# A change to a kernel

A Trainium2 kernel in raw Bass. Each change is traced through the code before it is run; then its result is given, and at the end why.

## The inputs

From the reference program:

~~~python
D_MODEL = 1024
BATCH = 1
SEQ = 256
DEPTH = 2
Q_BLOCK = 128
NEG_INF = -1e30
FORCE_SEL = 1e9
EPS = 1e-6
NSA_HEADS = 8
NSA_KV_GROUPS = 2
NSA_HPG = NSA_HEADS // NSA_KV_GROUPS
NSA_HEAD_DIM = 64
CMP_LEN = 32
CMP_STRIDE = 16
CMP_RATIO = CMP_LEN // CMP_STRIDE
CMP_HIDDEN = 128
SLC_BLOCK = 64
SLC_RATIO = SLC_BLOCK // CMP_STRIDE
SLC_TOPK = 16
SLC_LOCAL = 2
WINDOW = 512
MLA_HEADS = 8
MLA_Q_RANK = 256
MLA_KV_RANK = 128
MLA_NOPE_DIM = 64
MLA_ROPE_DIM = 32
MLA_QK_DIM = MLA_NOPE_DIM + MLA_ROPE_DIM
MLA_V_DIM = 64
ROPE_THETA = 10000.0
FOX_HEADS = 8
FOX_HEAD_DIM = 64
REL_BUCKETS = 32
REL_MAX_DIST = 128
N_BRANCHES = 3
N_GROUPS = 4
EXPERTS_PER_GROUP = 8
N_EXPERTS = N_GROUPS * EXPERTS_PER_GROUP
TOP_K_IN_GROUP = 2
EXPERT_DIM = 256
MOE_CHUNK = 128
NSA_Q_W = NSA_HEADS * NSA_HEAD_DIM
NSA_KV_W = 3 * 2 * NSA_KV_GROUPS * NSA_HEAD_DIM
NSA_G_W = 3 * NSA_HEADS
FOX_QKV_W = 3 * FOX_HEADS * FOX_HEAD_DIM
MERGE_W = N_BRANCHES * D_MODEL
D_IN = sum(IN_SPLITS)
~~~

The reference program's inputs, by name, type and shape:

~~~text
x: float32 [1, 256, 1024]
positions: int32 [1, 256]
rel_bias: float32 [32, 8]
norm_attn: float32 [2, 1024]
w_in: float32 [2, 1024, 6336]
b_merge: float32 [2, 3072]
cmp_pe: float32 [2, 32, 64]
cmp_k_w1: float32 [2, 2048, 128]
cmp_k_b1: float32 [2, 128]
cmp_k_w2: float32 [2, 128, 64]
cmp_v_w1: float32 [2, 2048, 128]
cmp_v_b1: float32 [2, 128]
cmp_v_w2: float32 [2, 128, 64]
mla_q_norm: float32 [2, 256]
mla_kv_norm: float32 [2, 128]
mla_w_uq: float32 [2, 256, 768]
mla_w_uk: float32 [2, 128, 512]
mla_w_uv: float32 [2, 128, 512]
fox_b_f: float32 [2, 8]
w_o_nsa: float32 [2, 512, 1024]
w_o_mla: float32 [2, 512, 1024]
w_o_fox: float32 [2, 512, 1024]
w_out: float32 [2, 1024, 1024]
norm_ffn: float32 [2, 1024]
moe_w_grp: float32 [2, 1024, 4]
moe_b_grp: float32 [2, 4]
moe_w_router: float32 [2, 1024, 32]
moe_b_router: float32 [2, 32]
moe_w_gate: float32 [2, 32, 1024, 256]
moe_w_up: float32 [2, 32, 1024, 256]
moe_w_down: float32 [2, 32, 256, 1024]
norm_final: float32 [1024]
~~~

## The kernel

This version passes the check below. Parts that the changes do not touch are left out, as marked.

~~~python
from contextlib import ExitStack
import numpy as np
import concourse.bass as bass
from concourse import mybir
from concourse.alu_op_type import AluOpType as ALU
F32 = mybir.dt.float32
I32 = mybir.dt.int32
U32 = mybir.dt.uint32
ACT = mybir.ActivationFunctionType
AX = mybir.AxisListType
ENG = mybir.EngineType
P = 128
D = 1024
T = 256
NT = T // P
DEPTH = 2
KD = D // P
EPS = 1e-6
BIG = 1e30
H = 8
DH = 64
NQ = H * DH
QK = 96
ROPE = 32
HALF = ROPE // 2
CMP = 16
NCMP = T // CMP - 1
HID = 128
# ... lines 29 to 41 stand in the diff
C_FQ, C_FK, C_FV, C_FF, C_MG = 1720, 2232, 2744, 3256, 3264
M_CQ, M_CKV, M_KR, M_FF, M_W = 24, 280, 408, 440, 448
L_MPA, L_MPB, L_NQ, L_KC, L_KS, L_KW, L_FQ, L_FK, L_FV, L_UQ, L_MRG, L_OUT = 0, 1, 2, 4, 5, 6, 7, 9, 11, 13, 14, 32
K_ID, K_TRI, K_ONES, K_STRICT, K_IOTA, K_HM, K_OK, K_MASK, K_INV, K_GRP, K_W = (
    0, 128, 256, 384, 512, 576, 584, 616, 872, 888, 920)
OH_W = 384
def shape_constants():
    p = np.arange(P)[:, None]
    j = np.arange(P)[None, :]
    c = np.zeros((P, K_W), np.float32)
    c[:, K_ID:K_ID + P] = p == j
    c[:, K_TRI:K_TRI + P] = j >= p
    c[:, K_ONES:K_ONES + P] = 1
    c[:, K_STRICT:K_STRICT + P] = j > p
    c[:, K_IOTA:K_IOTA + CAP] = np.arange(CAP)
    c[:, K_HM:K_HM + H] = (p // 16) == np.arange(H)[None, :]
    n = np.arange(16)[None, :]
    for t in range(NT):
        c[:, K_OK + 16 * t:K_OK + 16 * t + 16] = (t * P + p - (n * CMP + 31) >= 0) & (n < NCMP)
    c[:, K_MASK:K_MASK + T] = np.where(P + p - np.arange(T)[None, :] >= 0, 0, -8 * BIG)
    c[:, K_INV:K_INV + HALF] = np.float32(10000.0) ** (-np.arange(HALF, dtype=np.float32) / HALF)
    c[:, K_GRP:K_GRP + NE] = np.arange(NE) // (NE // NG)
    def onehot(dist, masked):
        n = np.maximum(dist, 0)
        ratio = np.log(np.maximum(n, 1).astype(np.float32) / np.float32(16)) / np.float32(np.log(8.0))
# ... lines 67 to 96 left out
def program(nc, A, out, ctx):
# ... lines 98 to 101 left out
    bank = [ctx.enter_context(nc.psum_tensor(f"bank{i}", [P, 512], F32)) for i in range(8)]
    ring = sb("ring", [P, SLOTS, SLOT])
    x = sb("x_res", [P, NT, D])
# ... lines 105 to 112 left out
    def region(at, *dims):
        n = int(np.prod(dims))
        assert at + n <= AW, (at, n)
        v = arena[:, at:at + n]
        if len(dims) == 2:
            v = v.rearrange("p (a b) -> p a b", b=dims[1])
        if len(dims) == 3:
            v = v.rearrange("p (a b c) -> p a b c", b=dims[1], c=dims[2])
        if len(dims) == 4:
            v = v.rearrange("p (a b c d) -> p a b c d", b=dims[1], c=dims[2], d=dims[3])
        return v
# ... lines 124 to 132 left out
    hT = region(0, KD, T)
    hA = region(2048, NT, D)
    mqT = region(2048, H, T)
    mixT = region(2048, KD, T)
# ... lines 137 to 145 left out
    bias8 = region(13184, H, T)
    cqT = region(13184, 2, T)
    ckvT = region(13696, T)
    prob = region(15232, 2, 2, 384)
    probT = region(16768, 2, 2, 384)
    cw1v = region(15232, 16, HID)
    vcbd = region(17280, H, DH)
    pc = region(17792, NT, P)
    pcT = region(18048, NT, P)
    of_ = region(18304, NT, NQ)
    om_ = region(19328, NT, NQ)
    on_ = region(20352, NT, NQ)
    qtm = region(18304, NT, H * QK)
    uv = region(19840, NQ)
    oT = region(21376, 3, 4, T)
    cw1k = region(20352, 16, HID)
    kcp = region(23424, 2, 3, P)
    hvr = region(24192, P)
    stage_b = region(24192, P)
    stage_pe = region(24320, P)
    cmpt = region(17280, 5, 64)
    bias0 = region(21376, H, P)
    krt = region(17792, 4, NT * HALF)
    qrt = region(2048, 4, NT * H * HALF)
    mexp = region(15232, 4, T)
# ... lines 171 to 178 stand in the diff
    hid = region(18944, 3, F)
    hidT = region(19712, 2, P)
    accsb = region(19968, KD, T)
    ovw = region(4096, 3, SLOT)
    ovS = region(10240, NT, CAP)
    ovW = region(10368, NT, CAP)
    ovT = region(10496, T)
    wrt = region(22016, KD, NG + NE)
    g_att = tiny(0, KD)
    g_ffn = tiny(8, KD)
    g_q = tiny(16, 2)
    g_kv = tiny(18, 1)
    b1 = tiny(20, 2)
    nbm = tiny(22, 24)
    bf = tiny(46, H)
    w2k = tiny(54, 2, DH)
    w2v = tiny(182, DH)
    ss = tiny(246, 8)
    rstd = tiny(254, 8)
    rexp = tiny(680, 8)
    ng = tiny(270, NT, 24)
    mx = tiny(318, 64)
    sm = tiny(382, 64)
    coef = tiny(446, 64)
    hidc = tiny(510, 2, 32)
# ... lines 204 to 206 left out
    rb = tiny(20, NG + NE)
    lg = tiny(56, NT, NG + NE)
# ... lines 209 to 212 left out
    el = tiny(270, NT, NE)
    rw = tiny(334, 16)
    oh = tiny(350, 2, NE)
    Msel = tiny(414, NT, NE)
    Wsel = tiny(478, NT, NE)
    Rk = tiny(542, NT, NE)
    cnt = tiny(606, NE)
# ... lines 220 to 222 left out
    landed = [sem(f"landed{i}") for i in range(SLOTS)]
# ... lines 224 to 227 left out
    def csem(name):
        first[name] = sem(name)
        return first[name]
# ... lines 231 to 295 left out
    s_oTa = csem("outT_read_by_scalar")
    s_mg = csem("merge_psum")
    s_mge = csem("merge_exp")
    s_mgd = csem("merge_read")
    s_op = csem("out_projected")
    s_ope = csem("out_added")
    s_wr = csem("router_w_loaded")
    s_lg = csem("logits_psum")
    s_rx = csem("router_exp_wanted")
    s_rxe = csem("router_exp")
    s_sel = csem("selected")
    s_rk = csem("ranks_psum")
    s_S = csem("selection_ready")
    s_sw = csem("weighted_selection")
    s_st = csem("selectionT_psum")
    s_std = csem("selectionT_read_by_vector")
    s_sta = csem("selectionT_read_by_scalar")
    s_yz = csem("zeros_ready")
    s_xg = csem("gathered_psum")
    s_xge = csem("gathered_read")
    s_gu = csem("gate_up_psum")
    s_ge = csem("gate_exp")
    s_hd = csem("expert_hidden")
    s_hdt = csem("expert_hiddenT_psum")
    s_hde = csem("expert_hiddenT_ready")
# ... lines 321 to 327 stand in the diff
    s_fin = csem("sumT_psum")
    s_fine = csem("sum_added")
    s_ow = csem("overflow_w_loaded")
    s_o = [csem(f"overflow_{n}") for n in
           ("selected", "gathered", "gathered_read", "gate_up", "gate_exp", "hidden", "hiddenT",
            "hiddenT_read", "out", "out_read", "steps", "weightT", "weightT_read", "summed")]
    nums = [s.num for s in first.values()]
    assert nums == list(range(nums[0], nums[-1] + 1)), nums
    layer_sems = range(nums[0], nums[-1] + 1)
    ALL = [ENG.DVE, ENG.Activation, ENG.PE, ENG.Pool, ENG.SP]
    def w_in_cols(layer, c0, n):
        return A["w_in"][layer].rearrange("(p k) c -> p k c", k=KD)[:, :, c0:c0 + n]
    def slot_cols(n, w):
        return ring[:, n % SLOTS, 0:KD * w].rearrange("p (k c) -> p k c", k=KD)
    def attention_load(sp, layer, n):
        done = landed[n % SLOTS]
        def whole(src, w=256):
            sp.dma_start(slot_cols(n, w), src).then_inc(done, 16)
        if n == L_MPA:
            whole(w_in_cols(layer, C_G, 256))
        elif n == L_MPB:
            sp.dma_start(slot_cols(n, 192)[:, :, 0:184], w_in_cols(layer, C_G + 256, 184)).then_inc(done, 16)
            sp.dma_start(slot_cols(n, 192)[:, :, 184:192], w_in_cols(layer, C_FF, 8)).then_inc(s_mpb, 16)
        elif n in (L_NQ, L_NQ + 1):
            whole(w_in_cols(layer, C_NQ + 256 * (n - L_NQ), 256))
        elif n in (L_KC, L_KS, L_KW):
            whole(w_in_cols(layer, {L_KC: C_KC, L_KS: C_KS, L_KW: C_KW}[n], 256))
        elif n < L_UQ:
            b = {0: C_FQ, 1: C_FK, 2: C_FV}[(n - L_FQ) // 2]
            whole(w_in_cols(layer, b + 256 * ((n - L_FQ) % 2), 256))
        elif n == L_UQ:
            sp.dma_start(ring[:, n % SLOTS, 0:1536],
                         A["mla_w_uq"][layer].rearrange("(p j) c -> p (j c)", j=2)).then_inc(done, 16)
            sp.dma_start(ring[:, n % SLOTS, 1536:2048], A["mla_w_uk"][layer]).then_inc(s_uk, 16)
        elif n < L_OUT:
            half, i = divmod(n - L_MRG, 9)
            if i < 3:
                w = A[("w_o_nsa", "w_o_mla", "w_o_fox")[i]][layer].rearrange("(c p) n -> p c n", c=4)
                sp.dma_start(ring[:, n % SLOTS, :].rearrange("p (c n) -> p c n", c=4),
                             w[:, :, 512 * half:512 * half + 512]).then_inc(done, 16)
            else:
                q, b = divmod(i - 3, 3)
                whole(w_in_cols(layer, C_MG + b * D + 512 * half + 256 * q, 256))
        else:
            i = n - L_OUT
            whole(A["w_out"][layer].rearrange("(k p) n -> p k n", k=KD)[:, :, 256 * i:256 * i + 256])
    def expert_load(sp, layer, e, i, slot, done):
        if i < 2:
            src = A["moe_w_gate" if i == 0 else "moe_w_up"][layer, e].rearrange("(p k) f -> p (k f)", k=KD)
# ... lines 377 to 383 stand in the diff
    ang = region(8192, 6, NT * HALF)
    u_ld = sem("setup_loaded")
    u_ms = sem("setup_mask_row")
    u_pe = sem("setup_psum")
    u_cp = sem("setup_copied")
    u_tb = sem("table_stored")
    u_ch = sem("setup_steps")
    u_sn = sem("setup_angles")
    with nc.Block() as block:
        @block.sync
        def _(sp):
            sp.dma_start(cst[:, :], A["shape_c"]).then_inc(u_ld, 16)
            sp.dma_start(ohs, A["shape_oh"]).then_inc(u_ld, 16)
            sp.dma_start(small[0:32, 0:H], A["rel_bias"]).then_inc(u_ld, 16)
            sp.dma_start(x[:, :, :], A["x"][0].rearrange("(t p) d -> p t d", p=P)).then_inc(u_ld, 16)
            for t in range(NT):
                sp.dma_start(pos_i[:, t:t + 1], A["positions"][0, t * P:(t + 1) * P].rearrange("(p o) -> p o", o=1))\
                  .then_inc(u_ld, 16)
            for n in range(SLOTS):
                attention_load(sp, 0, n)
            sp.wait_ge(u_cp, 1)
            sp.dma_start(table, tabs.unsqueeze(1).broadcast_to([H, P, OH_W])).then_inc(u_tb, 16)
            sp.wait_ge(u_tb, 16)
        @block.gpsimd
        def _(pool):
# ... lines 409 to 427 left out
        def _(dve):
# ... lines 429 to 447 left out
            for i, quarter in enumerate((0.25, 0.0)):
# ... lines 449 to 470 left out
    def norm_pool(pool, g, use):
        pool.wait_ge(s_ss, NT * (use + 1))
        g(pool.tensor_scalar(ss[:, 2:4], ss[:, 0:2], 1.0 / D, EPS, ALU.mult, ALU.add))
# ... lines 474 to 479 left out
    def norm_tensor(pe, use):
        pe.wait_ge(s_h, NT * (use + 1))
        for r in range(4):
            for j in range(2):
                for t in range(NT):
                    last = pe.transpose(bank[r][:, j * T + t * P:j * T + t * P + P],
                                        hA[:, t, 2 * r + j::KD], ident)
# ... lines 487 to 508 left out
    with nc.Fori(0, DEPTH) as layer:
        def ring_wait(eng, n):
            eng.wait_ge(landed[n % SLOTS], (layer * TURNS + (n // SLOTS + 1)) * 16)
        with nc.Block() as block:
            @block.sync
            def _(sp):
                small_loads = [
                    (g_att, A["norm_attn"][layer].rearrange("(p k) -> p k", k=KD)),
                    (g_ffn, A["norm_ffn"][layer].rearrange("(p k) -> p k", k=KD)),
                    (g_q, A["mla_q_norm"][layer].rearrange("(p k) -> p k", k=2)),
                    (g_kv, A["mla_kv_norm"][layer].rearrange("(p k) -> p k", k=1)),
                    (b1[:, 0:1], A["cmp_k_b1"][layer].rearrange("(p k) -> p k", k=1)),
                    (b1[:, 1:2], A["cmp_v_b1"][layer].rearrange("(p k) -> p k", k=1)),
                    (bf, A["fox_b_f"][layer].partition_broadcast(P)),
                    (stage_b[0:24, :], A["b_merge"][layer].rearrange("(c p) -> c p", p=P)),
                    (stage_pe[0:16, :], A["cmp_pe"][layer].rearrange("(m a) d -> m (a d)", a=2)),
                ]
                for dst, src in small_loads:
                    sp.dma_start(dst, src).then_inc(s_small, 16)
                sp.dma_start(cw1k, A["cmp_k_w1"][layer].rearrange("(m p) h -> p m h", p=P), max_dma_last_dim=512).then_inc(s_cw1, 16)
                sp.dma_start(cw1v, A["cmp_v_w1"][layer].rearrange("(m p) h -> p m h", p=P), max_dma_last_dim=512).then_inc(s_cw1, 16)
                for i in range(2):
                    sp.dma_start(w2k[:, i, :], A["cmp_k_w2"][layer]).then_inc(s_cw2, 16)
                sp.dma_start(w2v, A["cmp_v_w2"][layer]).then_inc(s_cw2, 16)
                sp.dma_start(uv, A["mla_w_uv"][layer]).then_inc(s_uv, 16)
                for n in range(SLOTS, ATT_LOADS + SLOTS):
                    m = n - SLOTS
                    if m < L_UQ:
                        sp.wait_ge(s_proj, m + 1)
                    elif m == L_UQ:
                        sp.wait_ge(s_mq, 4)
                        sp.wait_ge(s_mk, 4)
                    elif m < L_OUT:
                        sp.wait_ge(s_mg, 12 * ((m - L_MRG) // 9 + 1))
                    else:
                        sp.wait_ge(s_op, m - L_OUT + 1)
# ... lines 545 to 552 stand in the diff
                        sp.dma_start(bias8, bass.AP(table.tensor, P - 1, [[OH_W - 1, P], [P * OH_W, H], [1, T]]))\
                          .then_inc(s_bias, 16)
            @block.gpsimd
            def _(pool):
                g = Chain(pool, s_gch)
                pool.memset(kcp[:, :, 2, :], 0.0).then_inc(s_pz, 1)
                pool.wait_ge(s_pz, 1)
                norm_pool(pool, g, 0)
                pool.wait_ge(s_rstd, 1)
                pool.wait_ge(s_lss, 4)
                g(pool.tensor_scalar(ss[:, 2:4], ss[:, 4:6], 1.0 / 256, EPS, ALU.mult, ALU.add))
                g.sync()
                g(pool.tensor_scalar(ss[:, 0:2], ss[:, 6:8], 1.0 / P, EPS, ALU.mult, ALU.add))
                g.sync()
                pool.tensor_tensor(rstd[:, 2:4], ss[:, 2:4], rexp[:, 0:2], ALU.pow).then_inc(s_lrstd, 1)
                pool.wait_ge(s_lrstd, 1)
                pool.tensor_tensor(rstd[:, 4:6], ss[:, 0:2], rexp[:, 0:2], ALU.pow).then_inc(s_lrstd, 1)
            @block.tensor
            def _(pe):
                pe.wait_ge(s_small, 9 * 16)
                pe.transpose(bank[4][:, 0:24], stage_b[0:24, :], ident[0:24, 0:24])
                pe.transpose(bank[4][:, 32:48], stage_pe[0:16, :], ident[0:16, 0:16]).then_inc(s_prep, 1)
                norm_tensor(pe, 0)
                pe.wait_ge(s_hTd, 2)
                pe.wait_ge(s_hTa, 2)
                def columns(dst, weight):
                    for k in range(KD):
                        last = pe.matmul(dst, weight(k), hT[:, k, :], start=(k == 0), stop=(k == KD - 1))
                    return last
                def rows(dst, t, weight):
                    for k in range(KD):
                        last = pe.matmul(dst, hT[:, k, t * P:(t + 1) * P], weight(k),
                                         start=(k == 0), stop=(k == KD - 1))
# ... lines 586 to 609 left out
                for kv, w in enumerate((cw1k, cw1v)):
# ... lines 611 to 634 left out
                uq = ring[:, L_UQ % SLOTS, 0:1536].rearrange("p (j c) -> p j c", j=2)
                for i in range(4):
                    t, hf = divmod(i, 2)
# ... lines 638 to 642 left out
                for i in range(4):
                    if i >= 2:
                        pe.wait_ge(s_mke, i - 1)
                    for a in range(2):
                        h = 2 * i + a
                        last = pe.matmul(bank[5 + i % 2][0:DH, a * T:(a + 1) * T],
                                         ring[:, L_UQ % SLOTS, 1536 + DH * h:1536 + DH * h + DH], ckvT,
# ... lines 650 to 694 left out
                def operands(u):
                    br, c = divmod(u, 4)
# ... lines 697 to 761 left out
                for q in range(24):
                    m, b = divmod(q, 3)
# ... lines 764 to 772 left out
                    wo = ring[:, lo % SLOTS, :].rearrange("p (c n) -> p c n", c=4)
# ... lines 774 to 779 left out
                for i in range(4):
                    ring_wait(pe, L_OUT + i)
                    w = slot_cols(L_OUT + i, 256)
                    for t in range(NT):
                        for k in range(KD):
                            last = pe.matmul(bank[4 + i][:, t * T:(t + 1) * T], mixT[:, k, t * P:(t + 1) * P],
                                             w[:, k, :], start=(k == 0), stop=(k == KD - 1))
                    last.then_inc(s_op, 1)
            @block.scalar
            def _(act):
# ... lines 790 to 863 left out
                for q in range(24):
                    m, b = divmod(q, 3)
# ... lines 866 to 868 left out
                    act.activation(mexp[:, q % 4, :], bank[q % 4][:, 0:T], ACT.Exp, scale=-1.0,
                                   bias=nbm[:, b * KD + m:b * KD + m + 1]).then_inc(s_mge, 1)
            @block.vector
            def _(dve):
# ... lines 873 to 902 left out
                for i, (a, b) in enumerate(((k1, cos), (k2, sin), (k1, sin), (k2, cos))):
# ... lines 904 to 967 left out
                for i in range(4):
                    t, hf = divmod(i, 2)
# ... lines 970 to 974 left out
                for i, (lo, tr) in enumerate(((DH, 0), (DH + HALF, 1), (DH, 1), (DH + HALF, 0))):
# ... lines 976 to 1028 left out
                def shifted(u):
                    br, c = divmod(u, 4)
# ... lines 1031 to 1056 left out
                def read_out(g):
                    br, gg = divmod(g, 2)
# ... lines 1059 to 1094 left out
                for q in range(24):
                    m, b = divmod(q, 3)
                    e = mexp[:, q % 4, :]
                    dve.wait_ge(s_mge, q + 1)
                    s(dve.tensor_scalar(e, e, 1.0, None, ALU.add))
                    s.sync()
                    s(dve.reciprocal(e, e))
                    s.sync()
                    if b == 0:
                        dve.tensor_tensor(mixT[:, m, :], e, bank[q % 4][:, T:2 * T], ALU.mult).then_inc(s_mgd, 1)
                    else:
                        s(dve.tensor_tensor(mtmp[:, q % 2, :], e, bank[q % 4][:, T:2 * T], ALU.mult))
                        s.sync()
                        dve.wait_ge(s_mgd, q)
                        dve.tensor_tensor(mixT[:, m, :], mixT[:, m, :], mtmp[:, q % 2, :], ALU.add).then_inc(s_mgd, 1)
                for i in range(4):
                    dve.wait_ge(s_op, i + 1)
                    xi = x[:, :, 256 * i:256 * i + 256]
                    dve.tensor_tensor(xi, xi, two(bank[4 + i]), ALU.add)
        with nc.Block() as block:
            def got(eng, j, slot):
                eng.wait_ge(landed[slot], (layer * TURNS + j + (ATT_LOADS // SLOTS + 1)) * 16)
            @block.sync
            def _(sp):
                sp.dma_start(wrt[:, :, 0:NG], A["moe_w_grp"][layer].rearrange("(p k) g -> p k g", k=KD)).then_inc(s_wr, 16)
# ... lines 1120 to 1147 stand in the diff
                pool.memset(ysb, 0.0).then_inc(s_yz, 1)
            @block.tensor
            def _(pe):
                pe.wait_ge(s_yz, 1)
                norm_tensor(pe, 1)
                pe.wait_ge(s_hTd, 4)
                pe.wait_ge(s_hTa, 4)
                pe.wait_ge(s_wr, 64)
                for t in range(NT):
                    for k in range(KD):
                        last = pe.matmul(bank[4][:, t * 64:t * 64 + NG + NE], hT[:, k, t * P:(t + 1) * P], wrt[:, k, :],
                                         start=(k == 0), stop=(k == KD - 1))
                last.then_inc(s_lg, 1)
                zeros = ysb[:, 0, :].bitcast(mybir.dt.bfloat16)
                for b in range(4):
                    pe.matmul(bank[b][:, :], zeros[:, 0:P], zeros[:, 0:512], start=True, stop=False,
                              skip_group_check=True)
                pe.wait_ge(s_sel, 1)
                strict, ones = cst[:, K_STRICT:K_STRICT + P], cst[:, K_ONES:K_ONES + P]
                pe.matmul(bank[5][:, 0:NE], strict, Msel[:, 0, :], start=True, stop=True)
                pe.matmul(bank[5][:, NE:2 * NE], ones, Msel[:, 0, :], start=True, stop=False)
                pe.matmul(bank[5][:, NE:2 * NE], strict, Msel[:, 1, :], start=False, stop=True)
                pe.matmul(bank[5][:, 2 * NE:3 * NE], ones, Msel[:, 0, :], start=True, stop=False)
                pe.matmul(bank[5][:, 2 * NE:3 * NE], ones, Msel[:, 1, :], start=False, stop=True).then_inc(s_rk, 1)
                def gather(sel):
                    for half in range(2):
                        b = bank[7 - half]
                        for a in range(4):
                            for t in range(NT):
                                last = pe.matmul(b[:, a * P:(a + 1) * P], h2[:, t, 4 * half + a::KD], sel(t),
                                                 start=(t == 0), stop=(t == NT - 1))
# ... lines 1179 to 1210 stand in the diff
                        last.then_inc(s_gu, 1)
                        pe.wait_ge(s_ye, j * 4 + 2 * q)
                        gather(lambda t: Ssel[:, t, j * 2 + (q + 1), :])
                        pe.wait_ge(s_hd, j * 2 + (q + 1))
                        for a in range(2):
                            last = pe.transpose(bank[4][:, a * P:(a + 1) * P], hid[:, 2, a::2], ident)
                        last.then_inc(s_hdt, 1)
# ... lines 1218 to 1235 stand in the diff
                    for r in range(2):
                        for a in range(4):
                            last = pe.transpose(bank[4 + 2 * t + r][:, a * P:(a + 1) * P],
                                                accsb[:, 4 * r + a, t * P:(t + 1) * P], ident)
                        last.then_inc(s_fin, 1)
            @block.scalar
            def _(act):
                norm_scalar(act)
                norm_read_scalar(act, g_ffn, 1)
                act.wait_ge(s_rx, 1)
# ... lines 1246 to 1258 stand in the diff
                        act.activation(hid[:, 0, :], bank[4][:, 0:F], ACT.Exp, scale=-1.0).then_inc(s_ge, 1)
                        act.wait_ge(s_scat, j * 2 + q)
                        for n in range(2):
                            act.wait_ge(s_y, j * 4 + (2 * q + n + 1))
                            act.activation(ysb[:, q, 512 * n:512 * n + 512], bank[5 + n][:, :], ACT.Copy)\
                               .then_inc(s_ye, 1)
                act.wait_ge(s_acc, 1)
                for b in (2, 3):
                    act.activation(accsb[:, 2 * b:2 * b + 2, :], bank[b][:, :].rearrange("p (a t) -> p a t", a=2), ACT.Copy)\
                       .then_inc(s_aca, 1)
            @block.vector
            def _(dve):
                s = Chain(dve, s_dc2)
                norm_vector(dve, 1)
                norm_read_vector(dve, g_ffn, 1)
                s(dve.memset(lgp[:, :, NG:], -3e38))
                dve.wait_ge(s_wr, 64)
                dve.wait_ge(s_lg, 1)
                s(dve.tensor_tensor(lg, bank[4][:, 0:128].rearrange("p (t c) -> p t c", t=NT)[:, :, 0:NG + NE],
                                    rb.unsqueeze(1).broadcast_to([P, NT, NG + NE]), ALU.add))
                s.sync()
                s(dve.tensor_copy(lgp[:, :, 0:NG], lg[:, :, 0:NG]))
                s.sync()
                for t in range(NT):
                    s(dve.max(t8[:, t, :], lgp[:, t, :]))
# ... lines 1284 to 1294 left out
                for t in range(NT):
                    s(dve.tensor_scalar(el[:, t, :], cst[:, K_GRP:K_GRP + NE], gf[:, t:t + 1], -BIG,
# ... lines 1297 to 1320 left out
                s.sync()
                s(dve.tensor_tensor(rw[:, 10:12], rw[:, 8:10], rw[:, 4:6], ALU.mult))
                for t in range(NT):
                    for a in range(2):
                        s(dve.tensor_scalar(oh[:, a, :], cst[:, K_IOTA:K_IOTA + NE], gf[:, 2 + 2 * t + a:3 + 2 * t + a],
                                            None, ALU.is_equal))
                    s.sync()
                    s(dve.tensor_tensor(Msel[:, t, :], oh[:, 0, :], oh[:, 1, :], ALU.add))
                    s(dve.tensor_scalar(Wsel[:, t, :], oh[:, 0, :], rw[:, 8 + t:9 + t], None, ALU.mult))
                    s.sync()
                    last = dve.scalar_tensor_tensor(out=Wsel[:, t, :], in0=oh[:, 1, :], scalar=rw[:, 10 + t:11 + t],
                                                    in1=Wsel[:, t, :], op0=ALU.mult, op1=ALU.add)
                    if t == 0:
                        s(last)
                        s.sync()
                last.then_inc(s_sel, 1)
                dve.wait_ge(s_sel, 1)
                dve.wait_ge(s_rk, 1)
                s(dve.tensor_scalar(Rk, bank[5][:, 0:2 * NE].rearrange("p (t e) -> p t e", t=NT), 1.0, None, ALU.add))
                s.sync()
                s(dve.tensor_tensor(Rk, Rk, Msel, ALU.mult))
                s.sync()
                s(dve.tensor_scalar(Rk, Rk, -1.0, None, ALU.add))
                s(dve.tensor_reduce(cmax[:, 0:1], bank[5][:, 2 * NE:3 * NE], AX.X, ALU.max))
                s.sync()
# ... lines 1346 to 1352 stand in the diff
                    dve.tensor_tensor(XT[:, q, 4 * half:4 * half + 4, :], bank[7 - half][:, :].rearrange("p (a c) -> p a c", a=4),
                                      bc(g_ffn[:, 4 * half:4 * half + 4], [P, 4, P]), ALU.mult).then_inc(s_xge, 1)
# ... lines 1355 to 1372 stand in the diff
                        dve.wait_ge(s_ge, j * 2 + (q + 1))
                        s2(dve.tensor_scalar(hid[:, 0, :], hid[:, 0, :], 1.0, None, ALU.add))
                        s2.sync()
                        s2(dve.reciprocal(hid[:, 1, :], hid[:, 0, :]))
                        s2.sync()
                        s2(dve.tensor_tensor(hid[:, 1, :], hid[:, 1, :], bank[4][:, 0:F], ALU.mult))
                        s2.sync()
                        dve.wait_ge(s_hdt, j * 2 + q)
                        dve.tensor_tensor(hid[:, 2, :], hid[:, 1, :], bank[4][:, F:2 * F], ALU.mult).then_inc(s_hd, 1)
                        for half in range(2):
                            dve.wait_ge(s_xg, j * 4 + (2 * q + 3 + half))
                            gathered(half, 1 - q)
                        dve.wait_ge(s_hdt, j * 2 + (q + 1))
                        dve.wait_ge(s_y, j * 4 + 2 * q)
                        dve.tensor_copy(hidT, bank[4][:, 0:2 * P].rearrange("p (a c) -> p a c", a=2)).then_inc(s_hde, 1)
                dve.wait_ge(s_acc, 1)
                for b in (0, 1):
                    dve.tensor_copy(accsb[:, 2 * b:2 * b + 2, :], bank[b][:, :].rearrange("p (a t) -> p a t", a=2))\
                       .then_inc(s_acd, 1)
                for i in range(4):
                    t, r = divmod(i, 2)
                    dve.wait_ge(s_fin, i + 1)
                    xi = x[:, t, 512 * r:512 * r + 512]
                    dve.tensor_tensor(xi, xi, bank[4 + i][:, :], ALU.add)
        over = nc.values_load(ovf[0:1, 0:1], min_val=0, max_val=1)
        with nc.If(over > 0):
            (o_sel, o_xg, o_xge, o_gu, o_ge, o_hd, o_hdt, o_hde, o_y, o_ye, o_st, o_wt, o_wte, o_sum) = s_o
            over_sems = range(s_ow.num, s_o[-1].num + 1)
            XO = XT[:, 0, :, 0:CAP]
            with nc.Fori(1, PASSES):
                with nc.Block() as block:
                    @block.vector
                    def _(dve):
                        dve.tensor_scalar(Rk, Rk, -float(CAP), None, ALU.add)
                with nc.Fori(0, NE) as ex:
                    with nc.Block() as block:
                        @block.sync
                        def _(sp):
                            for i in range(3):
                                expert_load(sp, layer, ex, i, ovw[:, i, :], s_ow)
                        @block.vector
                        def _(dve):
                            s = Chain(dve, o_st)
                            for t in range(NT):
                                s(dve.tensor_scalar(ovS[:, t, :], cst[:, K_IOTA:K_IOTA + CAP], Rk[:, t, bass.ds(ex, 1)],
                                                    None, ALU.is_equal))
                            s.sync()
                            for t in range(NT):
# ... lines 1421 to 1427 stand in the diff
                            dve.wait_ge(o_ge, 1)
                            s(dve.tensor_scalar(hid[0:CAP, 0, :], hid[0:CAP, 0, :], 1.0, None, ALU.add))
                            s.sync()
                            s(dve.reciprocal(hid[0:CAP, 1, :], hid[0:CAP, 0, :]))
                            s.sync()
                            s(dve.tensor_tensor(hid[0:CAP, 1, :], hid[0:CAP, 1, :], bank[1][0:CAP, 0:F], ALU.mult))
                            s.sync()
                            dve.tensor_tensor(hid[0:CAP, 2, :], hid[0:CAP, 1, :], bank[1][0:CAP, F:2 * F],
                                              ALU.mult).then_inc(o_hd, 1)
                            dve.wait_ge(o_hdt, 1)
                            dve.tensor_copy(hidT[:, :, 0:CAP], bank[2][:, 0:2 * CAP].rearrange("p (a c) -> p a c", a=2))\
                               .then_inc(o_hde, 1)
                            for i in range(4):
                                t, n = divmod(i, 2)
                                dve.wait_ge(o_sum, i + 1)
                                xi = x[:, t, 512 * n:512 * n + 512]
                                dve.tensor_tensor(xi, xi, bank[(6, 7, 0, 1)[i]][:, :], ALU.add)
                        @block.scalar
                        def _(act):
                            act.wait_ge(o_gu, 1)
                            act.activation(hid[0:CAP, 0, :], bank[1][0:CAP, 0:F], ACT.Exp, scale=-1.0).then_inc(o_ge, 1)
                            for n in range(2):
                                act.wait_ge(o_y, n + 1)
                                act.activation(ysb[0:CAP, 0, 512 * n:512 * n + 512], bank[3 + n][0:CAP, :], ACT.Copy)\
                                   .then_inc(o_ye, 1)
                        @block.tensor
                        def _(pe):
                            pe.wait_ge(o_sel, 2)
                            for k in range(KD):
                                for t in range(NT):
                                    last = pe.matmul(bank[0][:, k * CAP:(k + 1) * CAP], h2[:, t, k::KD], ovS[:, t, :],
                                                     start=(t == 0), stop=(t == NT - 1))
                            last.then_inc(o_xg, 1)
                            for t in range(NT):
                                last = pe.transpose(bank[5][0:CAP, t * P:(t + 1) * P], ovW[:, t, :], ident)
# ... lines 1463 to 1465 left out
                            for k in range(KD):
                                last = pe.matmul(bank[1][0:CAP, :].rearrange("p (a f) -> p a f", a=2), XO[:, k, :],
                                                 ovw[:, 0:2, k * F:(k + 1) * F], start=(k == 0), stop=(k == KD - 1))
                            last.then_inc(o_gu, 1)
                            pe.wait_ge(o_hd, 1)
                            for a in range(2):
                                last = pe.transpose(bank[2][:, a * CAP:(a + 1) * CAP], hid[0:CAP, 2, a::2],
                                                    ident[0:CAP, 0:CAP])
                            last.then_inc(o_hdt, 1)
                            pe.wait_ge(o_hde, 1)
                            for n in range(2):
                                for a in range(2):
                                    last = pe.matmul(bank[3 + n][0:CAP, :], hidT[:, a, 0:CAP],
                                                     ovw[:, 2, a * D + 512 * n:a * D + 512 * n + 512],
# ... lines 1480 to 1483 left out
                            for i in range(4):
                                t, n = divmod(i, 2)
                                pe.matmul(bank[(6, 7, 0, 1)[i]][:, :], ovT[0:CAP, t * P:(t + 1) * P],
                                          ysb[0:CAP, 0, 512 * n:512 * n + 512], start=True, stop=True).then_inc(o_sum, 1)
                    nc.multi_engine_barrier(ALL, sems_to_clear=over_sems)
        nc.multi_engine_barrier(ALL, sems_to_clear=layer_sems)
    gfin = region(4096, D)
# ... lines 1491 to 1495 left out
    with nc.Block() as block:
# ... lines 1497 to 1508 left out
        def _(pool):
            g = Chain(pool, f_st)
            pool.wait_ge(f_ss, NT)
            g(pool.tensor_scalar(ss[:, 2:4], ss[:, 0:2], 1.0 / D, EPS, ALU.mult, ALU.add))
# ... lines 1513 to 1525 left out
def kernel(**inputs):
# ... lines 1527 to 1535 left out
    out = nc.dram_tensor("out_0", (1, T, D), F32, kind="ExternalOutput").ap()
# ... lines 1537 to 1539 left out
~~~

## The check

Each version is built for the chip and then run in the instruction-level simulator with its race detector on. The run must end, and the outputs must be finite and agree with the reference within bounds. A version can fail by a data race, a semaphore race, a deadlock, NaN or inf, wrong values, a read of memory that it has not written, or a refusal by the build. The simulator fills memory that was never written with NaN and refuses most reads of bytes that still belong to an earlier tile. The race detector takes semaphore waits and drains, with what follows from them, as order. Queue order serves between TensorE's matmuls and transposes, except in the row-tile case below; on another engine it does not order a compute instruction's write after an earlier compute instruction's read, whatever the distance. It also counts as data races, when nothing orders them, two engines on one PSUM bank and 32-partition quadrant, reads included; two matmuls from different row tiles of one tiling mode into one bank and quadrant; and two Pool instructions in which different Q7 cores both read or both write the same 16 partitions, the cores being counted from each operand's start partition. A wait on an engine's compute instruction covers its earlier compute instructions. Most reads of SBUF or PSUM bytes last written under another tensor's name are refused, padding included.

## Change 1, to the kernel above

~~~diff
--- before.py
+++ after.py
@@ -29,13 +29,13 @@
 NE = 32
 NG = 4
 F = 256
-CAP = 64
-NPAIR = NE // 2
+CAP = 32
+NGRP = NE // 4
 PASSES = T // CAP
 SLOTS = 12
 SLOT = 2048
 ATT_LOADS = 36
-LOADS = ATT_LOADS + 6 * NPAIR
+LOADS = ATT_LOADS + 12 * NGRP
 TURNS = LOADS // SLOTS
 assert LOADS % SLOTS == 0 and ATT_LOADS % SLOTS == 0
 C_NQ, C_KC, C_KS, C_KW, C_G = 0, 512, 768, 1024, 1280
@@ -171,8 +171,8 @@
     mtmp = region(16768, 2, T)
     otmp = region(22400, 512)
     h2 = region(2048, NT, D)
-    Ssel = region(4096, NT, NPAIR + 1, P)
-    STw = region(8448, NPAIR + 1, T)
+    Ssel = region(4096, NT, NGRP + 1, P)
+    STw = region(8448, NGRP + 1, T)
     Sw = region(12800, NE, CAP)
     XT = region(14848, 2, KD, P)
     ysb = region(16896, 2, D)
@@ -321,7 +321,7 @@
     s_y = csem("expert_out_psum")
     s_ye = csem("expert_out_read")
     s_dc2 = csem("vector_loop_steps")
-    s_scat = csem("pair_scattered")
+    s_scat = csem("group_scattered")
     s_acc = csem("experts_summed")
     s_acd = csem("sum_read_by_vector")
     s_aca = csem("sum_read_by_scalar")
@@ -377,7 +377,7 @@
         else:
             src = A["moe_w_down"][layer, e].rearrange("(p j) n -> p (j n)", j=2)
         sp.dma_start(slot, src).then_inc(done, 16)
-    PAIR = [(0, 0), (0, 1), (1, 0), (1, 1), (0, 2), (1, 2)]
+    GROUP = [(e, m) for e in range(4) for m in (0, 1)] + [(e, 2) for e in range(4)]
     ohs = arena[0:33, 0:OH_W + NT * 16 * P]
     rbe = small[0:33, 0:H]
     tabs = small[0:H, 16:16 + OH_W]
@@ -545,8 +545,8 @@
                     if n < ATT_LOADS:
                         attention_load(sp, layer, n)
                     else:
-                        q, i = divmod(n - ATT_LOADS, 6)
-                        expert_load(sp, layer, 2 * q + PAIR[i][0], PAIR[i][1], ring[:, n % SLOTS, :],
+                        i = n - ATT_LOADS
+                        expert_load(sp, layer, GROUP[i][0], GROUP[i][1], ring[:, n % SLOTS, :],
                                     landed[n % SLOTS])
                     if m == L_UQ:
                         sp.wait_ge(s_max, 4)
@@ -1120,28 +1120,26 @@
                 sp.dma_start(wrt[:, :, NG:], A["moe_w_router"][layer].rearrange("(p k) g -> p k g", k=KD)).then_inc(s_wr, 16)
                 sp.dma_start(rb[:, 0:NG], A["moe_b_grp"][layer].partition_broadcast(P)).then_inc(s_wr, 16)
                 sp.dma_start(rb[:, NG:], A["moe_b_router"][layer].partition_broadcast(P)).then_inc(s_wr, 16)
-                with sp.Fori(0, NPAIR // 2 - 1) as j:
-                    for q in range(2):
-                        for i, (e, m) in enumerate(PAIR):
-                            if i == 0:
-                                sp.wait_ge(s_gu, j * 2 + (q + 1))
-                            if i == 4:
-                                sp.wait_ge(s_y, j * 4 + (2 * q + 2))
-                            expert_load(sp, layer, j * 4 + (4 + 2 * q + e), m, ring[:, 6 * q + i, :], landed[6 * q + i])
+                with sp.Fori(0, NGRP - 1) as j:
+                    for i, (e, m) in enumerate(GROUP):
+                        if i == 0:
+                            sp.wait_ge(s_gu, j + 1)
+                        if i == 8:
+                            sp.wait_ge(s_y, j * 2 + 2)
+                        expert_load(sp, layer, j * 4 + (4 + e), m, ring[:, i, :], landed[i])
                 with sp.If(layer < DEPTH - 1):
                     for n in range(SLOTS):
-                        q, i = divmod(n, 6)
-                        if i == 0:
-                            sp.wait_ge(s_gu, NPAIR - 1 + q)
-                        if i == 4:
-                            sp.wait_ge(s_y, 2 * (NPAIR - 1 + q))
+                        if n == 0:
+                            sp.wait_ge(s_gu, NGRP)
+                        if n == 8:
+                            sp.wait_ge(s_y, 2 * NGRP)
                         attention_load(sp, DEPTH - 1, n)
             @block.gpsimd
             def _(pool):
                 g = Chain(pool, s_gc2)
                 norm_pool(pool, g, 1)
                 pool.wait_ge(s_rstd, 2)
-                g(pool.memset(Ssel[:, :, NPAIR, :], 0.0))
+                g(pool.memset(Ssel[:, :, NGRP, :], 0.0))
                 g.sync()
                 g(pool.memset(STw[:, 0, :], 0.0))
                 g.sync()
@@ -1179,32 +1177,32 @@
                         last.then_inc(s_xg, 1)
                 pe.wait_ge(s_S, 2)
                 gather(lambda t: Ssel[:, t, 0, :])
-                for i in range(8):
-                    t, r = divmod(i, 4)
+                for i in range(4):
+                    t, r = divmod(i, 2)
                     pe.wait_ge(s_sw, t + 1)
                     if i >= 2:
                         pe.wait_ge(s_std if i % 2 == 0 else s_sta, (i - 2) // 2 + 1)
                     for a in range(4):
                         last = pe.transpose(bank[4 + i % 2][:, a * P:(a + 1) * P],
-                                            Sw[:, 2 * (4 * r + a):2 * (4 * r + a) + 2, :].rearrange("p e c -> p (e c)"),
+                                            Sw[:, 4 * (4 * r + a):4 * (4 * r + a) + 4, :].rearrange("p e c -> p (e c)"),
                                             ident)
                     last.then_inc(s_st, 1)
-                pe.wait_ge(s_std, 4)
-                pe.wait_ge(s_sta, 4)
+                pe.wait_ge(s_std, 2)
+                pe.wait_ge(s_sta, 2)
                 def scatter(q, rhs):
                     for m in range(KD):
                         last = pe.matmul(bank[m // 2][:, (m % 2) * T:(m % 2 + 1) * T], ysb[:, q, m * P:(m + 1) * P], rhs,
                                          start=False, stop=False, skip_group_check=True)
                     return last
-                with pe.Fori(0, NPAIR // 2) as j:
+                with pe.Fori(0, NGRP // 2) as j:
                     for q in range(2):
                         pe.wait_ge(s_xge, j * 4 + (2 * q + 2))
                         pe.wait_ge(s_hde, j * 2 + q)
-                        for i in range(4):
-                            got(pe, j, 6 * q + i)
+                        for i in range(8):
+                            got(pe, j * 2 + q, i)
                         for k in range(KD):
-                            for e in range(2):
-                                w = ring[:, 6 * q + 2 * e:6 * q + 2 * e + 2, k * F:(k + 1) * F]
+                            for e in range(4):
+                                w = ring[:, 2 * e:2 * e + 2, k * F:(k + 1) * F]
                                 last = pe.matmul(bank[4][CAP * e:CAP * e + CAP, :].rearrange("p (a f) -> p a f", a=2),
                                                  XT[:, q, k, CAP * e:CAP * e + CAP], w,
                                                  start=(k == 0), stop=(k == KD - 1))
@@ -1218,18 +1216,18 @@
                         scatter(1 - q, STw[:, j * 2 + q, :]).then_inc(s_scat, 1)
                         pe.wait_ge(s_hde, j * 2 + (q + 1))
                         pe.wait_ge(s_xge, j * 4 + (2 * q + 4))
-                        for i in (4, 5):
-                            got(pe, j, 6 * q + i)
+                        for i in range(8, 12):
+                            got(pe, j * 2 + q, i)
                         for n in range(2):
                             for a in range(2):
-                                for e in range(2):
+                                for e in range(4):
                                     last = pe.matmul(bank[5 + n][CAP * e:CAP * e + CAP, :],
                                                      hidT[:, a, CAP * e:CAP * e + CAP],
-                                                     ring[:, 6 * q + 4 + e, a * D + 512 * n:a * D + 512 * n + 512],
+                                                     ring[:, 8 + e, a * D + 512 * n:a * D + 512 * n + 512],
                                                      start=(a == 0), stop=(a == 1))
                             last.then_inc(s_y, 1)
-                pe.wait_ge(s_ye, 2 * NPAIR)
-                scatter(1, STw[:, NPAIR, :]).then_inc(s_acc, 1)
+                pe.wait_ge(s_ye, 2 * NGRP)
+                scatter(1, STw[:, NGRP, :]).then_inc(s_acc, 1)
                 pe.wait_ge(s_acd, 2)
                 pe.wait_ge(s_aca, 2)
                 for t in range(NT):
@@ -1246,13 +1244,13 @@
                 act.activation(lgp[:, :, 0:NG], lgp[:, :, 0:NG], ACT.Exp).then_inc(s_rxe, 1)
                 act.wait_ge(s_rx, 2)
                 act.activation(rw[:, 4:6], rw[:, 2:4], ACT.Exp).then_inc(s_rxe, 1)
-                for i in (1, 3, 5, 7):
-                    t, r = divmod(i, 4)
+                for i in (1, 3):
+                    t, r = divmod(i, 2)
                     act.wait_ge(s_st, i + 1)
                     act.activation(STw[:, 1 + 4 * r:5 + 4 * r, t * P:(t + 1) * P],
                                    bank[5][:, :].rearrange("p (a c) -> p a c", a=4), ACT.Copy).then_inc(s_sta, 1)
                 act.wait_ge(s_yz, 1)
-                with act.Fori(0, NPAIR // 2) as j:
+                with act.Fori(0, NGRP // 2) as j:
                     for q in range(2):
                         act.wait_ge(s_gu, j * 2 + (q + 1))
                         act.wait_ge(s_hd, j * 2 + q)
@@ -1346,7 +1344,7 @@
                 dve.tensor_scalar(ovf[:, :], cmax[:, 0:1], float(CAP), None, ALU.is_gt)
                 slots = cst[:, K_IOTA:K_IOTA + CAP].unsqueeze(1).broadcast_to([P, NE, CAP])
                 def picked(t):
-                    return Ssel[:, t, 0:NPAIR, :].rearrange("p i (e c) -> p (i e) c", e=2)
+                    return Ssel[:, t, 0:NGRP, :].rearrange("p i (e c) -> p (i e) c", e=4)
                 for t in range(NT):
                     dve.tensor_tensor(picked(t), slots, bc(Rk[:, t, :], [P, NE, CAP]), ALU.is_equal).then_inc(s_S, 1)
                 def gathered(half, q):
@@ -1355,18 +1353,16 @@
                 dve.wait_ge(s_S, 2)
                 for t in range(NT):
                     if t:
-                        dve.wait_ge(s_st, 4)
+                        dve.wait_ge(s_st, 2)
                     dve.tensor_tensor(Sw, picked(t), bc(Wsel[:, t, :], [P, NE, CAP]), ALU.mult).then_inc(s_sw, 1)
-                    for r in (0, 2):
-                        i = 4 * t + r
-                        dve.wait_ge(s_st, i + 1)
-                        dve.tensor_copy(STw[:, 1 + 4 * r:5 + 4 * r, t * P:(t + 1) * P],
-                                        bank[4][:, :].rearrange("p (a c) -> p a c", a=4)).then_inc(s_std, 1)
+                    dve.wait_ge(s_st, 2 * t + 1)
+                    dve.tensor_copy(STw[:, 1:5, t * P:(t + 1) * P],
+                                    bank[4][:, :].rearrange("p (a c) -> p a c", a=4)).then_inc(s_std, 1)
                     if t == 0:
                         for half in range(2):
                             dve.wait_ge(s_xg, half + 1)
                             gathered(half, 0)
-                with dve.Fori(0, NPAIR // 2) as j:
+                with dve.Fori(0, NGRP // 2) as j:
                     for q in range(2):
                         s2 = Chain(dve, s_dch)
                         dve.sem_clear(s_dch)
@@ -1421,7 +1417,7 @@
                                 dve.tensor_scalar(ovW[:, t, :], ovS[:, t, :], Wsel[:, t, bass.ds(ex, 1)], None,
                                                   ALU.mult).then_inc(o_sel, 1)
                             dve.wait_ge(o_xg, 1)
-                            dve.tensor_tensor(XO, bank[0][:, :].rearrange("p (a c) -> p a c", a=KD),
+                            dve.tensor_tensor(XO, bank[0][:, 0:KD * CAP].rearrange("p (a c) -> p a c", a=KD),
                                               bc(g_ffn, [P, KD, CAP]), ALU.mult).then_inc(o_xge, 1)
                             dve.wait_ge(o_wt, 1)
                             dve.tensor_copy(ovT[0:CAP, :], bank[5][0:CAP, 0:T]).then_inc(o_wte, 1)
~~~

### Trace

1. Hunks in order.
- Constants: CAP 64 to 32, NPAIR=16 becomes NGRP=8, LOADS and PASSES follow.
- Regions: Ssel, STw, Sw and, through CAP, ovS and ovW.
- `s_scat` renamed; PAIR becomes a 12-entry GROUP.
- First expert load in the attention block; SP expert loop and the next layer's attention loads (`landed`, `s_gu`, `s_y`).
- Pool memset index.
- PE: transposes of Sw into banks 4 and 5, gate/up into bank 4, down into banks 5 and 6, last scatter.
- ScalarE: STw copies, loop count. VectorE: `picked`, STw copies, loop count, overflow read of bank 0.

2. Constants. LOADS = 36 + 12*8 = 132, and it was 36 + 6*16 = 132. TURNS stays 11, and 132 % 12 = 0. PASSES = 8, so `nc.Fori(1, PASSES)` takes 7 passes; with the main pass that is 8*32 = 256 = T ranks. Every token is still covered.

3. Arena.
- Ssel holds 2*9*128 = 2304 floats, 4096 to 6400.
- STw holds 9*256 = 2304, 8448 to 10752. Sw holds 1024, 12800 to 13824, below XT at 14848.
- ovS is 10240 to 10304, ovW 10368 to 10432, ovT 10496 to 10752. They overlap STw, which is dead by the overflow block. All shrink; nothing new overlaps live data.

The Pool memset of `Ssel[:, :, NGRP, :]` moves to 5120..5248 and 6272..6400. Could norm scratch, whose lines are left out, lie there? The memset follows `pool.wait_ge(s_rstd, 2)` and the wait on `s_ss`, so any square-sum scratch has been finished with; h2 ends at 4096.

4. K_IOTA. Only 32 columns are filled now. Printed readers take `K_IOTA + CAP` or `K_IOTA + NE`, both 32. Columns 32..63 are zero and no printed line reads them.

5. Ring contents. GROUP is (0,0),(0,1),(1,0),...,(3,1),(0,2)...(3,2). Slot 2e is gate and 2e+1 is up, matching `ring[:, 2 * e:2 * e + 2, ...]`; down is 8+e, matching `ring[:, 8 + e, ...]`. The first load uses i = n-36, slot n%12 = i, experts 0..3. The SP loop at j loads experts 4j+4+e, j = 0..6, the last being 28..31.

6. Landed counts. For G = 2j+q, `got(pe, j * 2 + q, i)` waits (11*layer + G + 4)*16. Attention gives turns 1..3, the first group turn 4, the SP loop turns 5..11. G=0 needs 4, G=3 needs 7, G=7 needs 11. The next layer's attention is turn 12, as `ring_wait` wants with layer=1. Can increments of two loads mix on one slot? SP reloads slots 0..7 only after `s_gu >= j+1`, issued after PE waited on those slots; slots 8..11 after `s_y >= 2j+2`. One DMA is in flight per slot, and the WAR on the weights is covered too.

7. Is there a cycle now that the ring holds only one group? PE at G=1 needs slots 0..7, freed by s_gu=1, then slots 8..11, freed by s_y=2, both from G=0. At G=7: s_gu=7 and s_y=14, from G=6. No wait points forward. For layer 0, the attention loads need s_gu 8 and s_y 16, the final totals.

8. Sw transposes.
- i=0: t0 r0, bank 4. i=1: t0 r1, bank 5. i=2: t1 r0, bank 4, after s_std 1. i=3: t1 r1, bank 5, after s_sta 1.
- DVE at t=0 waits s_st 1 and copies bank 4 to STw[1:5]; at t=1 it waits s_st 2 before rewriting Sw, then s_st 3.
- ACT waits 2, then 4, and writes STw[5:9]; the extent is 9.
- PE then waits s_std 2 and s_sta 2, the exact totals.

Each bank has one reader, and its rewrite waits for that reader. DVE's gathered read needs s_xg 1 and 2, which PE increments ahead of the transposes. No cycle.

9. Indices. `picked` views 8*4 by 32, so element (i,e) is expert 4i+e. The transposed block `Sw[:, 4 * (4 * r + a): +4, :]` is [128,128] with rows 32e+c, matching ysb rows. `Ssel[:, t, j * 2 + (q + 1), :]` reaches 8 at j=3, q=1, the zero block. STw index G+1 holds group G; STw[0] is zero and STw[8] goes to the last scatter. That one waits s_ye 16 = 8 groups * 2, and it takes ysb[1], the buffer of G=7.

10. Gate/up: does `start=(k == 0)` for four interleaved experts wipe a neighbour? Outputs sit at partitions 0, 32, 64 and 96, 32 rows each. The Trainium skill's PSUM page says start clears the bits of the bank times the quadrants written, and groups in different quadrants are independent. So expert e+1's start at k=0 leaves e alone. The same holds in banks 5 and 6, where a is outer and e inner.

11. Is a 32-column tile starting at partition 96 legal? The TensorE page allows output starts of 0/32/64/96 and lists 4x4 packing at K=M=32. Its note on quadrant 3 concerns the xbus_sel table. All these matmuls have K=128 from partition 0, thus no second row tile meets a bank. The rhs [128,2,256] gives 512 fp32, one bank. A builder rule beyond this is not visible.

12. Overflow is likelier now: 512 picks over 32 experts average 16, and a skewed expert may pass 32. Then:
- gather fills bank 0 columns 0..255, and the read is now `bank[0][:, 0:KD * CAP]`, so the rearrange gives c=32, matching XO;
- ovW transposes go to bank 5 rows 0:32; bank 2 uses 64 columns; the ident slice is 32x32;
- the last matmuls contract over K=32, rows 0..31, all one row tile;
- bank 0 is reused for i=2 after o_xge. Lines 1463-1465 and 1480-1483 are left out.

Rk falls by 32 per pass, and unselected entries stay negative. Up to 7*32 loop trips per layer cost simulator time, nothing else visible.

13. Remaining wait arithmetic in the loops uses j*2+q, with four trips of two: s_ge, s_hd, s_hde and s_hdt run to 8, consistently. ACT waits s_y up to 3*4+4 = 16.

14. Weighing. No printed line yields a fault. The riskiest new access is the 32-row output at partition 96 of bank 4 with interleaved starts, closed by the per-quadrant zero region and the allowed start 96. What remains is a builder refusal of that tile, or the overflow path now being taken. The forecast is a pass.

Verdict before the run: it passes the check (chance of passing: 83 in 100).

### Result

The version passed the check.

## Why change 1 passed

A near version was refused by the build:

~~~text
AssertionError: tensor_tensor free size mismatch: AP[0] has 256 elements per partition, AP[1] has 512 elements per partition
  line 1533, in kernel: build(nc, aps, out)
  line 96, in build: program(nc, A, out, ctx)
  line 1409, in program: @block.vector
  line 1420, in _: dve.tensor_tensor(XO, bank[0][:, :].rearrange("p (a c) -> p a c", a=KD),
~~~

From that version to this one:

~~~diff
--- before.py
+++ after.py
@@ -1418,5 +1418,5 @@
                                                   ALU.mult).then_inc(o_sel, 1)
                             dve.wait_ge(o_xg, 1)
-                            dve.tensor_tensor(XO, bank[0][:, :].rearrange("p (a c) -> p a c", a=KD),
+                            dve.tensor_tensor(XO, bank[0][:, 0:KD * CAP].rearrange("p (a c) -> p a c", a=KD),
                                               bc(g_ffn, [P, KD, CAP]), ALU.mult).then_inc(o_xge, 1)
                             dve.wait_ge(o_wt, 1)
~~~

`CAP = 32` halves every view sized by it, but a view of a whole PSUM bank does not shrink. In the overflow block `XO = XT[:, 0, :, 0:CAP]` now has 8 * 32 = 256 elements per partition. The gather writes `bank[0][:, k * CAP:(k + 1) * CAP]`, columns 0 to 255.

The near version still read `bank[0][:, :]`: 512 elements, so its rearrange gave c = 64. The build said "AP[0] has 256 elements per partition, AP[1] has 512". The rule comes from that message: the operands of a `tensor_tensor` must have equal free sizes. With `CAP = 64` the full bank was exactly 8 * 64 = 512. Here `bank[0][:, 0:KD * CAP]` gives 256 and c = 32, and leaves out columns that the gather does not write.

The other sharp place is four experts interleaved in bank 4 with `start=(k == 0)`. Their outputs `bank[4][CAP * e:CAP * e + CAP, :]` start at partitions 0, 32, 64 and 96, one quadrant each. The Trainium skill's PSUM page states that a start clears the bits of the bank times the quadrants written, so no expert clears another's. The pass is consistent with this; a version with shared quadrants was not run.

On a chip. No chip run of this version is shown, and a pass in the simulator leaves that open.

The trace in hindsight. Step 12 decided it: it matched the 256-column read of bank 0 to `XO`, the very line the near version lacked. Step 10 closed the interleaved starts by the quadrant rule. One detail of step 3 is false: it says that all the regions shrink, but `ovT = region(10496, T)` does not depend on `CAP` and keeps its 256 floats. Its conclusion, that nothing new overlaps live data, is not harmed, since `ovT` has not moved or grown. 

The pass settles step 11's doubt about a builder rule against the 32-row tile at partition 96, for build and simulator. Step 3's scratch question rested partly on left-out norm lines. Step 12 left the waits of the overflow block's left-out lines open; for bank 0's reuse the printed `pe.wait_ge(o_hd, 1)` suffices, since VectorE raises `o_hd` after its read of bank 0. Whether the test's inputs enter the overflow passes at run time is not shown; the build traces them regardless.

To carry over. When a tile capacity is halved, look for operands written as a whole bank that equalled the old capacity times a count, in rarely taken branches too, and compare element counts per partition. For groups interleaved in one bank that each begin with their own start, check that each output keeps its own 32-partition quadrant or quadrants.
